# A change to a kernel

A Trainium2 kernel in Tile for eight cores. Each change is traced through the code before it is run; then its result is given, and at the end why.

## The inputs

From the reference program:

~~~python
D_MODEL = 1024
BATCH = 1
SEQ = 512
DEPTH = 2
GRID_W = 64
CTX_LEN = 256
FOUR_GROUPS = 4
FOUR_GROUP_W = D_MODEL // 16
FOUR_WIDTH = FOUR_GROUPS * FOUR_GROUP_W
RET_HEADS = 4
RET_HEAD_DIM = (3 * D_MODEL // 8) // 4
RET_WIDTH = RET_HEADS * RET_HEAD_DIM
NA_HEADS = 6
NA_HEAD_DIM = (3 * D_MODEL // 8) // 6
NA_WIDTH = NA_HEADS * NA_HEAD_DIM
PROJ_WIDTH = FOUR_WIDTH + 4 * RET_WIDTH + 3 * NA_WIDTH
SPLIT_IDX = (FOUR_WIDTH,
             FOUR_WIDTH + RET_WIDTH,
             FOUR_WIDTH + 2 * RET_WIDTH,
             FOUR_WIDTH + 3 * RET_WIDTH,
             FOUR_WIDTH + 4 * RET_WIDTH,
             FOUR_WIDTH + 4 * RET_WIDTH + NA_WIDTH,
             FOUR_WIDTH + 4 * RET_WIDTH + 2 * NA_WIDTH)
RET_CHUNK = 128
NA_WIN_ROWS = 8
NA_WIN_COLS = 16
NA_QBLOCK_COLS = 16
NA_KBLOCK_COLS = NA_QBLOCK_COLS + NA_WIN_COLS
D_FF = ((8 * D_MODEL // 3 + 255) // 256) * 256
ROPE_BASE = 10000.0
NORM_EPS = 1e-6
NEG_INF = -1e30
_drawn_inputs = setup_float32
def setup_float32(seed: int = 0) -> dict:
    key = jax.random.key(0)
    ks = jax.random.split(key, 20)
    nrm = lambda k, shape, s: jax.random.normal(k, shape, jnp.float32) * s
    gamma0 = 1.0 - 2.0 ** (-5.0 - np.arange(RET_HEADS))
    logit0 = jnp.asarray(np.log(gamma0 / (1.0 - gamma0)).astype(np.float32))
    return {
        "x": nrm(ks[0], (BATCH, SEQ, D_MODEL), 1.0),
        "c": nrm(ks[1], (BATCH, D_MODEL), 1.0),
        "ctx": nrm(ks[2], (BATCH, CTX_LEN, D_MODEL), 1.0),
        "c_ctx": nrm(ks[3], (D_MODEL,), 1.0),
        "w_ada": nrm(ks[4], (DEPTH, D_MODEL, 6 * D_MODEL), 0.5 * D_MODEL ** -0.5),
        "b_ada": nrm(ks[5], (DEPTH, 6 * D_MODEL), 0.01),
        "g_mix": 1.0 + nrm(ks[6], (DEPTH, D_MODEL), 0.05),
        "w_in": nrm(ks[7], (DEPTH, D_MODEL, PROJ_WIDTH), D_MODEL ** -0.5),
        "ret_decay_logit": logit0[None, None, :] + nrm(ks[8], (DEPTH, 2, RET_HEADS), 0.1),
        "ret_norm_g": 1.0 + nrm(ks[9], (DEPTH, RET_WIDTH), 0.05),
        "w_four": nrm(ks[10], (DEPTH, FOUR_WIDTH, FOUR_WIDTH), FOUR_WIDTH ** -0.5),
        "na_rpb": nrm(ks[11], (DEPTH, NA_HEADS, 2 * NA_WIN_ROWS - 1, 2 * NA_WIN_COLS - 1), 0.1),
        "w_out": nrm(ks[12], (DEPTH, D_MODEL, D_MODEL), D_MODEL ** -0.5),
        "g_ffn": 1.0 + nrm(ks[13], (DEPTH, D_MODEL), 0.05),
        "w1": nrm(ks[14], (DEPTH, D_MODEL, D_FF), D_MODEL ** -0.5),
        "w3": nrm(ks[15], (DEPTH, D_MODEL, D_FF), D_MODEL ** -0.5),
        "w2": nrm(ks[16], (DEPTH, D_FF, D_MODEL), D_FF ** -0.5),
        "g_final": 1.0 + nrm(ks[17], (D_MODEL,), 0.05),
    }
def setup_float32(seed=0):
    import zlib
    import numpy as np
    out = dict(_drawn_inputs(seed))
    spreads = {}
    factors = {'b_ada': 3.607, 'g_mix': 2.967, 'ret_norm_g': 6.584, 'na_rpb': 8.0, 'g_ffn': 6.245}
    for name, (base, spread) in spreads.items():
        noise = np.random.default_rng([zlib.crc32(name.encode()), seed]).standard_normal(out[name].shape)
        drawn = base * np.exp(spread * noise) if base else spread * noise
        out[name] = jnp.asarray(drawn.astype(out[name].dtype))
    for name, factor in factors.items():
        out[name] = (out[name] * factor).astype(out[name].dtype)
    return out
def setup_inputs():
    return {k: jnp.asarray(v).astype(jnp.bfloat16) for k, v in setup_float32(0).items()}
~~~

## The kernel

This version passes the check below.

~~~python
import numpy as np
import ml_dtypes
import concourse.bass as bass
from concourse import mybir
from concourse.expressions import s_assert_within, smax, smin
BF = mybir.dt.bfloat16
F32 = mybir.dt.float32
I32 = mybir.dt.int32
ACT = mybir.ActivationFunctionType
ALU = mybir.AluOpType
AX = mybir.AxisListType
G8 = [list(range(8))]
D = 1024
NEG = -1e30
EPS = 1e-6
KS = 96 ** -0.5
def input_shard_spec():
    c8 = ("core_a", "core_b", "hbm")
    return {
        "x": (None, None, c8),
        "ctx": (None, None, c8),
        "w_out": (None, None, c8),
        "w1": (None, None, c8),
        "w3": (None, None, c8),
        "w2": (None, c8, None),
        "g_mix": (None, c8),
        "g_ffn": (None, c8),
        "g_final": (c8,),
    }
def _tables():
    bf = ml_dtypes.bfloat16
    p = np.arange(128)
    ident = np.eye(128)
    tok = np.arange(512)
    nat = (tok % 8) * 64 + tok // 8
    row, col = nat // 64, nat % 64
    inv = 10000.0 ** (-np.arange(24) / 24.0)
    ar, ac = inv[:, None] * row[None], inv[:, None] * col[None]
    cos = np.zeros((128, 512)); sin = np.zeros((128, 512))
    cos[:96] = np.concatenate([np.cos(ar), np.cos(ar), np.cos(ac), np.cos(ac)])
    sin[:96] = np.concatenate([np.sin(ar), np.sin(ar), np.sin(ac), np.sin(ac)])
    perm = np.zeros((128, 128))
    for b in (0, 48):
        for i in range(24):
            perm[b + 24 + i, b + i] = -1.0
            perm[b + i, b + 24 + i] = 1.0
    w = np.arange(64)
    aw = 2 * np.pi * np.outer(w, w) / 64
    cw = np.zeros((128, 128))
    cw[:64, :64] = np.cos(aw); cw[:64, 64:] = -np.sin(aw)
    masks = []
    for j, c0 in ((0, 0), (1, 8), (3, 32)):
        cq = 16 * j + p // 8
        ws = np.clip(cq - 8, 0, 48)
        kc = c0 + np.arange(256) // 8
        masks.append((kc[None] >= ws[:, None]) & (kc[None] < ws[:, None] + 16))
    cb = np.concatenate([ident, perm, cw, cos, sin] + [np.where(m, 0.0, NEG) for m in masks], 1).astype(bf)
    nj = np.stack([nat[kb * 128 + p] for kb in range(4)], 1)
    lj = np.stack([p, p + 128], 1)
    m2 = np.stack([p < 64, p >= 64], 1)
    cf = np.concatenate([ident, nj, lj, m2], 1).astype(np.float32)
    def dft(n, pos):
        a = 2 * np.pi * ((pos[:, None] * pos[None]) % n) / n
        t = np.stack([np.cos(a), np.sin(a)], 1) / np.sqrt(n * 64.0)
        return np.ascontiguousarray(t.reshape(n // 128, 128, 2, n).transpose(1, 0, 2, 3)).astype(bf)
    return cb, cf, dft(512, nat), dft(256, np.arange(256))
def kernel(tc, ins, outs):
    nc = tc.nc
    pid = nc.partition_id()
    from contextlib import ExitStack
    es = ExitStack()
    with es:
        const = es.enter_context(tc.sbuf_pool(name="const", bufs=1))
        wp = es.enter_context(tc.sbuf_pool(name="wp", bufs=1))
        wk = es.enter_context(tc.sbuf_pool(name="wk", bufs=2))
        big = es.enter_context(tc.sbuf_pool(name="big", bufs=1))
        rxp = es.enter_context(tc.sbuf_pool(name="rxp", bufs=3))
        ps = es.enter_context(tc.psum_pool(name="ps", bufs=1))
        _body(tc, nc, ins, outs, pid, const, wp, wk, big, rxp, ps)
def _body(tc, nc, ins, outs, pid, const, wp, wk, big, rxp, ps):
    V, S, P, T = nc.vector, nc.scalar, nc.gpsimd, nc.tensor
    b4 = pid % 4
    isb = pid // 4
    bb = smax(pid, 4) - 4
    hs = bb + bb // 2
    qoff = smin(pid, 4) * 96 + isb * 1152 + hs * 64 + 256
    goff = smin(pid, 4) * 96 + bb * 64 + 1408 - isb * 1792
    qoff = s_assert_within(qoff, 256, 2048)[0]
    goff = s_assert_within(goff, 0, 1696)[0]
    hs = s_assert_within(hs, 0, 4)[0]
    cbn, cfn, dln, dcn = _tables()
    cb = const.tile([128, cbn.shape[1]], BF, name="cb")
    cf = const.tile([128, cfn.shape[1]], F32, name="cf")
    tdl = const.tile([128, 4, 2, 512], BF, name="tdl")
    tdc = const.tile([128, 2, 2, 256], BF, name="tdc")
    ident, perm, cw = cb[:, 0:128], cb[:, 128:256], cb[:, 256:384]
    cosT, sinT = cb[:, 384:896], cb[:, 896:1408]
    msk = lambda v: cb[:, 1408 + 256 * v:1664 + 256 * v]
    identf = cf[:, 0:128]
    nj = lambda kb: cf[:, 128 + kb:129 + kb]
    lj = lambda lb: cf[:, 132 + lb:133 + lb]
    hm = lambda h: cf[:, 134 + h:135 + h]
    onesb = const.tile([128, 128], BF, name="onesb")
    onesf = const.tile([128, 128], F32, name="onesf")
    V.memset(onesb[:], 1.0)
    V.memset(onesf[:], 1.0)
    prow = const.tile([14, 128], BF, name="prow")
    prow2 = const.tile([5, 128], BF, name="prow2")
    P.memset(prow2[:], 0.0)
    ld = nc.sync.dma_start
    la = nc.scalar.dma_start
    cbd = nc.inline_tensor(cbn, name="tab_cb")
    nc_cf = nc.inline_tensor(cfn, name="tab_cf")
    cv = const.tile([128, 2, 8], BF, name="cv")
    la(out=cv[:, 0, :], in_=ins["c"][0].rearrange("(p k) -> p k", k=8))
    la(out=cv[:, 1, :], in_=ins["c_ctx"][:].rearrange("(p k) -> p k", k=8))
    la(out=prow[0:12, :], in_=ins["b_ada"][:, :].rearrange("l (j n) -> (l j) n", j=6)[:, bass.ds(pid * 128, 128)])
    la(out=prow[12:14, :], in_=ins["g_mix"][:, :])
    wada = [wp.tile([128, 8, 6, 128], BF, name=f"wada{l}", tag="wada") for l in range(2)]
    def load_ada(l, j0, j1):
        src = ins["w_ada"][l].rearrange("(p k) (j n) -> p k j n", k=8, j=6)
        return [ld(out=wada[l][:, :, j, :], in_=src[:, :, j, bass.ds(pid * 128, 128)]) for j in range(j0, j1)]
    load_ada(0, 0, 2)
    xin = const.tile([128, 6, 128], BF, name="xin")
    ld(out=xin[:, 0:2, :], in_=ins["ctx"][0].rearrange("(t p) f -> p t f", p=128))
    ld(out=xin[:, 2:6, :], in_=ins["x"][0].rearrange("(t p) f -> p t f", p=128))
    csil = const.tile([128, 8, 2], BF, name="csil")
    cth = const.tile([128, 2, 8], F32, name="cth")
    S.activation(cth[:], cv[:], ACT.Tanh, scale=0.5)
    V.tensor_scalar(cth[:], cth[:], 0.5, 0.5, ALU.mult, ALU.add)
    V.tensor_tensor(csil[:], cth[:].rearrange("p v k -> p k v"), cv[:].rearrange("p v k -> p k v"), ALU.mult)
    la(out=cb[:, 0:128], in_=cbd[:, 0:128])
    la(out=cf[:, 128:], in_=nc_cf[:, 128:])
    dk = const.tile([128, 4], BF, name="dk")
    ld(out=dk[:].rearrange("p (l d) -> p l d", l=2),
       in_=ins["ret_decay_logit"][:, :, bass.ds(b4, 1)].rearrange("l d o -> o l d").broadcast_to([128, 2, 2]))
    ld(out=cf[:, 0:128], in_=nc_cf[:, 0:128])
    win = [wp.tile([128, 8, 4, 128], BF, name=f"win{l}", tag="win") for l in range(2)]
    wo = [wp.tile([128, 8, 128], BF, name=f"wo{l}") for l in range(2)]
    woh = [wp.tile([128, 2, 128], BF, name=f"woh{l}") for l in range(2)]
    wtop = [wp.tile([128, 2, 128], BF, name=f"wtop{l}") for l in range(2)]
    wf = [wp.tile([128, 2, 256], BF, name=f"wf{l}") for l in range(2)]
    w1 = [wp.tile([128, 8, 352], BF, name=f"w1{l}", tag="w1") for l in range(2)]
    w3 = [wp.tile([128, 8, 352], BF, name=f"w3{l}", tag="w3") for l in range(2)]
    w2 = [wp.tile([128, 3, 1024], BF, name=f"w2{l}", tag="w2") for l in range(2)]
    for l in range(2):
        P.memset(wo[l][64:128, 0:4, :], 0.0)
        P.memset(woh[l][:], 0.0)
    FULL, HALF = [0, 2, 3, 5], [1, 4]
    def load_win(l):
        v = ins["w_in"][l].rearrange("(k p) c -> p k c", p=128)
        r = [ld(out=win[l][:, :, j, :], in_=v[:, :, bass.ds(qoff + 384 * j, 128)]) for j in range(3)]
        return r + [ld(out=win[l][:, :, 3, :], in_=v[:, :, bass.ds(goff, 128)])]
    def load_wo(l):
        w = ins["w_out"][l]
        r = [ld(out=wo[l][0:96, 0:4, :], in_=w[256:640, :].rearrange("(h p) c -> p h c", p=96))]
        for i in range(4):
            r.append(ld(out=wo[l][0:64, 4 + i, :], in_=w[640 + 64 * FULL[i]:704 + 64 * FULL[i], :]))
        for i in range(2):
            r.append(ld(out=woh[l][0:64, i, :], in_=w[640 + 64 * HALF[i]:704 + 64 * HALF[i], :]))
        r.append(ld(out=wtop[l][:], in_=w[0:256, :].rearrange("(t p) c -> p t c", p=128)))
        r.append(ld(out=wf[l][:], in_=ins["w_four"][l].rearrange("(t p) c -> p t c", p=128)))
        return r
    erow = const.tile([128, 2, 2, 288], BF, name="erow")
    zer = const.tile([128, 288], BF, name="zer")
    P.memset(zer[:], 0.0)
    rown = nc.dram_tensor("rpbown", [2, 2, 15, 32], BF)
    rscr = [nc.dram_tensor(f"rpbscr{i}", [128, 288], BF) for i in range(4)]
    def rpb_spread():
        for i in range(4):
            ld(out=bass.AP(rscr[i], 1, [[2305, 16], [288, 8], [1, 256]]),
               in_=bass.AP(rown, i * 480 + 7 * 32, [[0, 16], [-32, 8], [1, 256]]))
    def rpb_fetch():
        for i in range(4):
            ld(out=erow[:, i // 2, i % 2, :], in_=rscr[i][:, :])
    load_win(0)
    ld(out=prow2[0:2, :], in_=ins["g_ffn"][:, :])
    ld(out=prow2[2:3, :], in_=ins["g_final"][:].unsqueeze(0))
    ld(out=prow2[3:5, 0:96], in_=ins["ret_norm_g"][:, bass.ds(b4 * 96, 96)])
    ld(out=rown[:, :, :, 31:32], in_=zer[0:60, 0:1])
    for l in range(2):
        ld(out=rown[l, :, :, 0:31], in_=ins["na_rpb"][l][bass.ds(hs, 2), :, :])
    for i in range(4):
        ld(out=rscr[i][:, :], in_=zer[:])
    rpb_spread()
    rpb_fetch()
    dep = mybir.DependencyInfo(mybir.DependencyClass.Sync, mybir.DependencyReason.DATA)
    def load_ffn(l, kk):
        v1, v3 = [ins[n][l].rearrange("(k p) c -> p k c", p=128) for n in ("w1", "w3")]
        q = [ld(out=w1[l][:, k:k + kk, :], in_=v1[:, k:k + kk, :]) for k in range(0, 8, kk)]
        q += [ld(out=w3[l][:, k:k + kk, :], in_=v3[:, k:k + kk, :]) for k in range(0, 8, kk)]
        q += [ld(out=w2[l][:, t, :], in_=ins["w2"][l][t * 128:(t + 1) * 128, :]) for t in range(2)]
        return q + [ld(out=w2[l][0:96, 2, :], in_=ins["w2"][l][256:352, :])]
    def pace(q, gate, n):
        for i, x in enumerate(q):
            tc.add_manual_dep(x.ins, (gate if i < n else q[i - n]).ins.name, dep, reason="pace")
    def late_loads(gate):
        q = [ld(out=cb[:, 128:], in_=cbd[:, 128:])]
        q.append(ld(out=tdc[:], in_=nc.inline_tensor(dcn, name="tab_dc")[:, :, :, :]))
        q += load_wo(0)
        q.append(ld(out=tdl[:], in_=nc.inline_tensor(dln, name="tab_dl")[:, :, :, :]))
        q += load_ada(0, 2, 6)
        q += load_ffn(0, 8)
        pace(q, gate, len(q))
    def paced_loads(gate):
        q = []
        hk = [slice(0, 4), slice(4, 8)]
        va = ins["w_ada"][1].rearrange("(p k) (j n) -> p k j n", k=8, j=6)
        vi = ins["w_in"][1].rearrange("(k p) c -> p k c", p=128)
        def ada_(*js):
            for j in js:
                for k in hk:
                    q.append(ld(out=wada[1][:, k, j, :], in_=va[:, k, j, bass.ds(pid * 128, 128)]))
        ada_(0, 1, 4, 5)
        for j in range(4):
            for k in hk:
                q.append(ld(out=win[1][:, k, j, :], in_=vi[:, k, bass.ds(goff if j == 3 else qoff + 384 * j, 128)]))
        ada_(2, 3)
        q.extend(load_wo(1))
        pace(q, gate, 2)
    lnk = const.tile([128, 1], F32, name="lnk")
    P.memset(lnk[:], float(np.log(KS)))
    rowp = const.tile([128, 512], F32, name="rowp")
    delta = const.tile([128, 1280], F32, name="delta")
    P.iota(rowp[:], [[1, 64], [64, 8]], base=0, channel_multiplier=0, allow_small_or_imprecise_dtypes=True)
    P.iota(delta[:, 0:896], [[1, 112], [64, 8]], base=-48, channel_multiplier=0, allow_small_or_imprecise_dtypes=True)
    P.iota(delta[:, 896:1280], [[1, 384]], base=-128, channel_multiplier=-1, allow_small_or_imprecise_dtypes=True)
    P.tensor_scalar(delta[:, 0:896], delta[:, 0:896], nj(0), None, ALU.subtract)
    Bp = [big.tile([128, 2, 3, 256], BF, name=f"Bp{l}") for l in range(2)]
    junk = const.tile([128, 1], F32, name="junk")
    def table(f, src):
        S.activation(junk[:], src, f)
    def mm(name="mm"):
        return ps.tile([128, 512], F32, name="pmm", tag="mm", bufs=3)
    def po():
        return ps.tile([128, 512], F32, name="pso", tag="o", bufs=3)
    def pt(dt=F32):
        n = 512 if dt == F32 else 1024
        return ps.tile([128, n], dt, name="pst", tag="t", bufs=2)
    mhalf = const.tile([128, 2], F32, name="mhalf")
    P.memset(mhalf[:], -0.5)
    def rsqrt(out, in_):
        P.tensor_tensor(out, in_, mhalf[:], ALU.pow)
    def rsqrt_v(out, x):
        y, a, t, m = [wk.tile([128, 2], I32 if i == 0 else F32, name=f"rq{i}", bufs=3)[:] for i in range(4)]
        V.tensor_scalar(y, x.bitcast(I32), -0.5, 1597463007.0, ALU.mult, ALU.add)
        yf = y.bitcast(F32)
        V.tensor_tensor(a, yf, yf, ALU.mult)
        V.tensor_scalar(m, yf, 0.375, None, ALU.mult)
        V.tensor_tensor(t, a, x, ALU.mult)
        V.scalar_tensor_tensor(a, t, -10.0 / 3.0, t, ALU.add, ALU.mult)
        V.scalar_tensor_tensor(out, a, 5.0, m, ALU.add, ALU.mult)
    trig = []
    def exchange(*xs):
        with tc.collective(replica_groups=G8, shared_outs=[x[1] for x in xs], sems=len(xs)) as cc:
            inc = []
            for (kind, dst, src, _), r in zip(xs, cc.sems):
                kw = {"repeat": "R p f -> S p R f"} if kind == "g" else {"rearrange": "R p S f -> S p R f"}
                inc.append(cc.remote_dma_broadcast_einops(dst, src, remote_sem=r, **kw))
                trig.append(cc.last_trigger)
            for (kind, dst, src, _), r, i in zip(xs, cc.sems, inc):
                cc.wait_inc(r, i, acquire=[dst])
        return [x[3] for x in xs]
    pp = const.tile([128, 24], F32, name="pp")
    tp = pt(BF)
    T.transpose(tp[:, 0:14], prow[:], ident[0:14, 0:14])
    V.tensor_copy(pp[:, 0:12], tp[:, 0:12])
    V.tensor_scalar(pp[:, 12:14], tp[:, 12:14], 32.0, None, ALU.mult)
    ada = [const.tile([128, 6, 2], F32, name=f"ada{l}") for l in range(2)]
    gsm = [const.tile([128, 2], F32, name=f"gsm{l}") for l in range(2)]
    gsf = [const.tile([128, 2], F32, name=f"gsf{l}") for l in range(2)]
    def do_ada(l, j0, j1):
        p = pt()
        for j in range(j0, j1):
            for k in range(8):
                T.matmul(p[:, 2 * j:2 * j + 2], lhsT=wada[l][:, k, j, :], rhs=csil[:, k, :], start=k == 0, stop=k == 7)
        for j in range(j0, j1):
            V.tensor_scalar(ada[l][:, j, :], p[:, 2 * j:2 * j + 2], pp[:, 6 * l + j:6 * l + j + 1], None, ALU.add)
        for (j, gs, gi) in ((1, gsm[l], 12 + l), (4, gsf[l], 14 + l)):
            if j0 <= j < j1:
                V.tensor_scalar(gs[:], ada[l][:, j, :], 1.0, pp[:, gi:gi + 1], ALU.add, ALU.mult)
    do_ada(0, 0, 2)
    xr = const.tile([128, 768], F32, name="xr")
    tx = pt(BF)
    for t in range(6):
        T.transpose(tx[:, t * 128:(t + 1) * 128], xin[:, t, :], ident)
    V.tensor_copy(xr[:, 0:256], tx[:, 0:256])
    for t in range(4):
        cp = V.tensor_copy if t < 2 else S.copy
        cp(xr[:, 256:768].rearrange("p (c r) -> p r c", r=8)[:, 2 * t:2 * t + 2, :],
                      tx[:, 256 + t * 128:384 + t * 128].rearrange("p (r c) -> p r c", r=2))
    CH = [(0, 1), (256, 0), (512, 0)]
    def warm(n, src=None):
        src = pays[2][:].bitcast(BF) if src is None else src
        w = pt()
        for i in range(n):
            T.matmul(w[:, 0:256], lhsT=onesb[:], rhs=src[:, 0:256], start=i == 0, stop=i == n - 1)
    def new_pay():
        return wk.tile([128, 131], F32, name="pay", bufs=3)
    last = []
    def prep_x(c, gs, sh, payf):
        c0, v = CH[c]
        x = xr[:, c0:c0 + 256]
        pay = payf[:].bitcast(BF)
        sq = wk.tile([128, 256], BF, name="sq")
        S.activation(sq[:], x, ACT.Square)
        V.tensor_scalar(pay[:, 0:256], x, gs[:, v:v + 1], None, ALU.mult)
        V.tensor_copy(pay[:, 256:258], sh)
        p = pt()
        for t in range(2):
            T.matmul(p[:, t:t + 1], lhsT=sq[:, t * 128:(t + 1) * 128], rhs=onesb[:, 0:1], start=True, stop=True)
        last.append(V.tensor_scalar(payf[:, 129:131], p[:, 0:2], D * EPS / 8, None, ALU.add))
    def xX(payf):
        rx = rxp.tile([128, 8, 131], F32, name="rx", bufs=4)
        return "g", rx[:], payf[:], rx
    def xM(c):
        rm = rxp.tile([128, 8, 384], BF, name="rm", bufs=2)
        return "g", rm[:], mixp[c][:], rm
    def xA(snd):
        rr = rxp.tile([128, 8, 256], BF, name="rr", bufs=2)
        return "a", rr[:], snd[:], rr
    def send_x(c, gs, sh):
        payf = new_pay()
        prep_x(c, gs, sh, payf)
        return exchange(xX(payf))[0]
    evac, mark, hold = [], [None], [None]
    def held(x):
        if hold[0] is not None:
            tc.add_manual_dep(x.ins, hold[0].ins.name, dep, reason="order")
        return x
    def stats(rxf, rsq=None, after=None):
        ss = wk.tile([128, 2], F32, name="ss")
        r = V.tensor_reduce(ss[:], rxf[:, :, 129:131].rearrange("p r t -> p t r"), AX.X, ALU.add)
        if after is not None:
            tc.add_manual_dep(r.ins, after.ins.name, dep, reason="order")
        rs = wk.tile([128, 2], F32, name="rs", bufs=4)
        (rsq or rsqrt)(rs[:], ss[:])
        dg = wk.tile([128, 256], F32, name="dg")
        for t in range(2):
            V.tensor_scalar(dg[:, t * 128:(t + 1) * 128], identf, rs[:, t:t + 1], None, ALU.mult)
        return rs, dg
    def spread(dg):
        p = pt()
        T.matmul(p[:, 0:256], lhsT=onesf[:], rhs=dg[:], start=True, stop=True)
        rb = wk.tile([128, 256], F32, name="rb", bufs=3)
        S.copy(rb[:], p[:, 0:256])
        return rb
    pays = [new_pay() for c in range(3)]
    for c in range(3):
        prep_x(c, gsm[0], ada[0][:, 0, :], pays[c])
    rx1 = exchange(*[xX(p) for p in pays])
    late_loads(trig[2])
    lgt = const.tile([128, 4], F32, name="lgt")
    nlg = const.tile([128, 4], F32, name="nlg")
    ksid = const.tile([128, 128], BF, name="ksid")
    tmp4 = const.tile([128, 4], F32, name="tmp4")
    lg4 = const.tile([128, 12], F32, name="lg4")
    EL = [big.tile([128, 1280 if l == 0 else 896], BF, name=f"EL{l}") for l in range(2)]
    Dx = [big.tile([128, 2, 512], BF, name=f"Dx{l}") for l in range(2)]
    def params():
        tp2 = pt(BF)
        T.transpose(tp2[:, 0:5], prow2[:], ident[0:5, 0:5])
        V.tensor_scalar(pp[:, 14:17], tp2[:, 0:3], 32.0, None, ALU.mult)
        V.tensor_scalar(pp[:, 17:19], tp2[:, 3:5], 0.5 * 96 ** 0.5, None, ALU.mult)
    def log_gamma():
        e, t, t2, q = tmp4, lg4[:, 0:4], lg4[:, 4:8], lg4[:, 8:12]
        V.tensor_scalar(e[:], dk[:], -1.0, None, ALU.mult)
        V.tensor_tensor(e[:], e[:], dk[:], ALU.min)
        S.activation(e[:], e[:], ACT.Exp)
        V.tensor_scalar(t, e[:], 2.0, None, ALU.add)
        V.reciprocal(t, t)
        V.tensor_tensor(t, t, e[:], ALU.mult)
        V.tensor_tensor(t2, t, t, ALU.mult)
        V.tensor_scalar(q, t2, 1.0 / 13, None, ALU.mult)
        for c in (11, 9, 7, 5, 3):
            V.scalar_tensor_tensor(q, q, 1.0 / c, t2, ALU.add, ALU.mult)
        V.scalar_tensor_tensor(q, q, 1.0, t, ALU.add, ALU.mult)
        V.tensor_scalar(lgt[:], dk[:], 0.0, None, ALU.min)
        V.scalar_tensor_tensor(lgt[:], q, -2.0, lgt[:], ALU.mult, ALU.add)
        V.tensor_scalar(nlg[:], lgt[:], -1.0, None, ALU.mult)
        V.tensor_scalar(ksid[:], ident, KS, None, ALU.mult)
    dsc = const.tile([2, 2, 6], F32, name="dsc")
    def decay_cols():
        for l in range(2):
            d = dsc[:, l, :]
            P.tensor_scalar(d[:, 4:5], lgt[0:2, 2 * l:2 * l + 1], identf[0:2, 0:1], None, ALU.mult)
            P.tensor_scalar(d[:, 5:6], lgt[0:2, 2 * l + 1:2 * l + 2], identf[0:2, 1:2], None, ALU.mult)
            P.tensor_tensor(d[:, 0:1], d[:, 4:5], d[:, 5:6], ALU.subtract)
            P.tensor_scalar(d[:, 1:2], d[:, 5:6], 512.0, None, ALU.mult)
            P.tensor_tensor(d[:, 2:3], d[:, 5:6], d[:, 4:5], ALU.subtract)
            P.tensor_scalar(d[:, 3:4], d[:, 4:5], 256.0, float(np.log(KS)), ALU.mult, ALU.add)
    a2s = [const.tile([128, 896], F32, name=f"da2{l}") for l in range(2)]
    def decay_ctx():
        a2 = wk.tile([128, 384], F32, name="da2", bufs=1)
        i = V.tensor_scalar(a2[:], delta[:, 896:1280], nlg[:, 1:2], None, ALU.mult)
        tc.add_manual_dep(i.ins, last[2].ins.name, dep, reason="order")
        V.scalar_tensor_tensor(a2[:], delta[:, 896:1280], lgt[:, 0:1], a2[:], ALU.mult, ALU.min)
        S.activation(EL[0][:, 896:1280], a2[:], ACT.Exp, bias=lnk[:])
        V.tensor_tensor(EL[0][:, 1024:1152], EL[0][:, 1024:1152], ksid[:], ALU.add)
    def decay_a(l):
        a2 = a2s[l]
        S.activation(a2[:], delta[:, 0:896], ACT.Copy, scale=nlg[:, 2 * l + 1:2 * l + 2])
        V.scalar_tensor_tensor(a2[:], delta[:, 0:896], lgt[:, 2 * l:2 * l + 1], a2[:], ALU.mult, ALU.min)
    def decay_b(l):
        er = wk.tile([2, 512], BF, name="de1", bufs=1)
        kk = wk.tile([2, 256], BF, name="de2", bufs=1)
        d = dsc[:, l, :]
        S.activation(er[:], rowp[0:2, :], ACT.Exp, bias=d[:, 1:2], scale=d[:, 0:1])
        S.activation(kk[:], delta[0:2, 1024:1280], ACT.Exp, bias=d[:, 3:4], scale=d[:, 2:3])
        S.activation(EL[l][:, 0:896], a2s[l][:], ACT.Exp, bias=lnk[:])
        P.tensor_tensor(EL[l][:, 384:512], EL[l][:, 384:512], ksid[:], ALU.add)
        for lb in range(2):
            p = po()
            T.matmul(p[:], lhsT=kk[:, lb * 128:(lb + 1) * 128], rhs=er[:], start=True, stop=True)
            V.tensor_copy(Dx[l][:, lb, :], p[:])
    def bias(l):
        for h in range(2):
            for v, off in ((0, 0), (1, -8), (2, -16)):
                e = erow[:, l, h, off + 16:off + 272].rearrange("p (r t) -> p t r", r=8)
                P.tensor_tensor(Bp[l][:, h, v, :].rearrange("p (t r) -> p t r", r=8), e,
                                msk(v).rearrange("p (t r) -> p t r", r=8), ALU.add)
    def fold(l):
        wft = wk.tile([128, 2, 256], BF, name="wft")
        tq = pt(BF)
        for i in range(2):
            for j in range(2):
                T.transpose(tq[:, (j * 2 + i) * 128:(j * 2 + i + 1) * 128], wf[l][:, i, j * 128:(j + 1) * 128], ident)
        V.tensor_copy(wft[:].rearrange("p j i -> p (j i)"), tq[:, 0:512])
        pf = mm()
        for g in range(4):
            for j in range(2):
                T.matmul(pf[64:128, g * 128:(g + 1) * 128], lhsT=wft[:, j, g * 64:(g + 1) * 64], rhs=wtop[l][:, j, :],
                         start=j == 0, stop=j == 1)
        V.tensor_copy(wo[l][64:128, 4:8, :].rearrange("p g c -> p (g c)"), pf[64:128, :])
    qT = big.tile([128, 768], BF, name="qT")
    kT = big.tile([128, 768], BF, name="kT")
    gT = big.tile([128, 768], BF, name="gT")
    vt = big.tile([128, 6, 130], BF, name="vt")
    P.memset(vt[:, :, 0:1], 0.0)
    P.memset(vt[:, :, 129:130], 0.0)
    mixp = [big.tile([128, 384], BF, name=f"mixp{c}") for c in range(3)]
    for c in range(3):
        P.memset(mixp[c][:], 0.0)
    bcol = [const.tile([128, 4, 2], F32, name=f"bcol{l}") for l in range(2)]
    vb = [const.tile([128, 2, 128], F32, name=f"vb{l}") for l in range(2)]
    dests = {0: qT, 1: kT, 3: gT}
    def inproj(l, c, rx, done):
        c0, v = CH[c]
        rs, dg = stats(rx, rsqrt_v if l == 0 else None, evac[-1] if l == 0 and c else None)
        rx = rx[:].bitcast(BF)
        js = [1] if (l == 1 and c == 0) else [1, 0, 3]
        pj = {}
        def group(j):
            n = 256 if j in done else 258
            p = pj[j] = mm()
            for k in range(8):
                T.matmul(p[:, 0:n], lhsT=win[l][:, k, j, :], rhs=rx[:, k, 0:n], start=k == 0, stop=k == 7)
            if j not in done:
                done.add(j)
                S.copy(bcol[l][:, j, :], p[:, 256:258])
        for j in js[:2]:
            group(j)
        rb = spread(dg)
        for j in js:
            if j not in pj:
                group(j)
            t = wk.tile([128, 256], F32, name="ipt")
            evac.append(V.tensor_tensor(t[:], pj[j][:, 0:256], rb[:], ALU.mult))
            S.activation(dests[j][:, c0:c0 + 256], t[:], ACT.Identity, bias=bcol[l][:, j, v:v + 1])
        if c == 0:
            p = mm()
            for vv in range(2):
                for k in range(8):
                    T.matmul(p[:, vv * 128:(vv + 1) * 128], lhsT=rx[:, k, 256 + vv:257 + vv].broadcast_to([128, 128]),
                             rhs=win[l][:, k, 2, :], start=k == 0, stop=k == 7)
            V.tensor_copy(vb[l][:].rearrange("p a b -> p (a b)"), p[:, 0:256])
        for t in range(2):
            p = mm()
            for k in range(8):
                T.matmul(p[:, 0:128], lhsT=rx[:, k, t * 128:(t + 1) * 128], rhs=win[l][:, k, 2, :], start=k == 0, stop=k == 7)
            mark[0] = V.scalar_tensor_tensor(vt[:, c0 // 128 + t, 1:129], p[:, 0:128], rs[:, t:t + 1], vb[l][:, v, :], ALU.mult, ALU.add)
    def rope(c):
        c0, q0 = c * 256, (c - 1) * 256
        for src, dst in ((kT, kr), (qT, qr)):
            p = po()
            held(T.matmul(p[0:96, 0:256], lhsT=perm[0:96, 0:96], rhs=src[0:96, c0:c0 + 256], start=True, stop=True))
            a = wk.tile([128, 256], BF, name="ra")
            b = wk.tile([128, 256], BF, name="rb2")
            held(V.tensor_tensor(a[0:96, :], src[0:96, c0:c0 + 256], cosT[0:96, q0:q0 + 256], ALU.mult))
            V.tensor_tensor(b[0:96, :], p[0:96, 0:256], sinT[0:96, q0:q0 + 256], ALU.mult)
            V.tensor_tensor(dst[0:96, q0:q0 + 256], a[0:96, :], b[0:96, :], ALU.add)
    qr = big.tile([128, 512], BF, name="qr")
    kr = big.tile([128, 512], BF, name="kr")
    def mixtiles():
        return {"W": wk.tile([128, 1536], BF, name="mW"), "sg": wk.tile([128, 256], BF, name="sg", bufs=3),
                "sm": wk.tile([128, 4], F32, name="msm", bufs=3), "on": wk.tile([128, 192], BF, name="mon", bufs=3)}
    def ret1(l, c, X):
        c0 = c * 256
        W = X["W"][:].rearrange("p (k f) -> p k f", f=256)
        if c:
            u = slice((c - 1) * 256, c * 256)
            keys = [(kT[0:96, lb * 128:(lb + 1) * 128], Dx[l][:, lb, u], lb) for lb in range(2)]
            keys += [(kr[0:96, kb * 128:(kb + 1) * 128], EL[l][:, 384 - 128 * kb + (c - 1) * 256:640 - 128 * kb + (c - 1) * 256], 2 + kb) for kb in range(4)]
            qq = qr[0:96, u]
        else:
            keys = [(kT[0:96, lb * 128:(lb + 1) * 128], EL[l][:, 1024 - 128 * lb:1280 - 128 * lb], lb) for lb in range(2)]
            qq = qT[0:96, 0:256]
        th = wk.tile([128, 256], BF, name="sgt")
        held(S.activation(th[0:96, :], gT[0:96, c0:c0 + 256], ACT.Tanh, scale=0.5))
        for n in range(0, len(keys), 2):
            p = po()
            i = keys[n][2]
            for m in range(2):
                held(T.matmul(p[:, m * 256:(m + 1) * 256], lhsT=keys[n + m][0], rhs=qq, start=True, stop=True))
            for m in range(2):
                V.tensor_tensor(W[:, i + m, :], p[:, m * 256:(m + 1) * 256], keys[n + m][1], ALU.mult)
        V.scalar_tensor_tensor(X["sg"][0:96, :], th[0:96, :], 1.0, gT[0:96, c0:c0 + 256], ALU.add, ALU.mult)
    def ret2(l, c, X):
        W = X["W"][:].rearrange("p (k f) -> p k f", f=256)
        nk = 6 if c else 2
        ss, rs = X["sm"][:, 0:2], X["sm"][:, 2:4]
        o = po()
        for t in range(2):
            for i in range(nk):
                T.matmul(o[:, t * 96:(t + 1) * 96], lhsT=W[:, i, t * 128:(t + 1) * 128], rhs=vt[:, i, 1:97],
                         start=i == 0, stop=i == nk - 1)
            j = wk.tile([128, 96], BF, name="rjunk")
            S.activation(j[:], o[:, t * 96:(t + 1) * 96], ACT.Square, accum_out=ss[:, t:t + 1])
        (V if c else P).tensor_scalar(ss, ss, 96 * EPS, None, ALU.add)
        (rsqrt_v if c else rsqrt)(rs, ss)
        for t in range(2):
            S.activation(X["on"][:, t * 96:(t + 1) * 96], o[:, t * 96:(t + 1) * 96], ACT.Copy, scale=rs[:, t:t + 1])
    def ret3(l, c, X):
        tq = pt(BF)
        for t in range(2):
            T.transpose(tq[0:96, t * 128:(t + 1) * 128], X["on"][:, t * 96:(t + 1) * 96], ident)
        V.scalar_tensor_tensor(mixp[c][0:96, 0:256], tq[0:96, 0:256],
                               pp[0:96, 17 + l:18 + l], X["sg"][0:96, :], ALU.mult, ALU.mult)
    PC = {0: [(2, 0, 128, 0), (3, 0, 128, 128)], 1: [(3, 0, 128, 64), (2, 64, 128, 0), (4, 0, 64, 192)],
          2: [(4, 0, 128, 64), (3, 64, 128, 0), (5, 0, 64, 192)], 3: [(4, 0, 128, 0), (5, 0, 128, 128)]}
    WS = {0: 0, 1: 64, 2: 192, 3: 256}
    qz = big.tile([128, 2, 768], BF, name="qz")
    def qsplit(c):
        for h in range(2):
            held(V.tensor_scalar(qz[:, h, c * 256:(c + 1) * 256], qT[:, c * 256:(c + 1) * 256], hm(h), 0.125, ALU.mult, ALU.mult))
    vx = big.tile([128, 2, 130], BF, name="vx")
    def vmix():
        for b in range(2):
            P.tensor_copy(vx[64:128, b, :], vt[64:128, 2 + b, :])
            P.tensor_copy(vx[0:64, b, :], vt[0:64, 4 + b, :])
    def units(c, par):
        return [(u, h, jj, 2 * (c - 1) + jj) for u, (h, jj) in enumerate(((par, 0), (par, 1), (1 - par, par)))]
    def pcs(c, j):
        if not c:
            return [(lb, 0, 128, lb * 128) for lb in range(2)]
        r = list(PC[j])
        r[1:1] = [(lb, 0, 128, 256 + lb * 128) for lb in range(2)]
        return r
    def na1(l, c, par, X):
        n = 256 if c else 0
        for u, h, jj, j in units(c, par):
            q = qz[:, h, c * 256 + jj * 128:c * 256 + (jj + 1) * 128]
            p = po()
            if c:
                var = {0: 0, 1: 1, 2: 1, 3: 2}[j]
                T.matmul(p[:, 0:256], lhsT=q, rhs=kT[:, 256 + WS[j]:512 + WS[j]], start=True, stop=False)
                T.matmul(p[:, 0:256], lhsT=ident, rhs=Bp[l][:, h, var, :], start=False, stop=True)
            T.matmul(p[:, n:n + 256], lhsT=q, rhs=kT[:, 0:256], start=True, stop=True)
            m = wk.tile([128, 1], F32, name="nm", bufs=3)
            V.tensor_reduce(m[:], p[:, 0:n + 256], AX.X, ALU.max, negate=True)
            S.activation(X["W"][:, u * 512:u * 512 + n + 256], p[:, 0:n + 256], ACT.Exp, bias=m[:], accum_out=X["sm"][:, u:u + 1])
    def na2(l, c, par, X, mid=()):
        n = 256 if c else 0
        o = po()
        rc = wk.tile([128, 4], F32, name="nrc")
        for u, h, jj, j in units(c, par):
            pieces = pcs(c, j)
            tq = pt(BF)
            for i, (vi, r0, r1, w) in enumerate(pieces):
                i = min(i, 3)
                T.transpose(tq[r0:r1, i * 128:(i + 1) * 128], X["W"][:, u * 512 + w:u * 512 + w + r1 - r0], ident)
            pT = wk.tile([128, 512], BF, name="npT", bufs=3)
            cp = S.copy if u == 1 else V.tensor_copy
            cp(pT[:, 0:n + 256], tq[:, 0:n + 256])
            vo = 1 + 64 * h
            if u < len(mid):
                mid[u]()
            np_ = min(len(pieces), 4)
            for i in range(np_):
                vv = vx[:, j - 1, vo:vo + 64] if pieces[i][1] else vt[:, pieces[i][0], vo:vo + 64]
                T.matmul(o[:, u * 64:(u + 1) * 64], lhsT=pT[:, i * 128:(i + 1) * 128], rhs=vv, start=i == 0, stop=i == np_ - 1)
            V.reciprocal(rc[:, u:u + 1], X["sm"][:, u:u + 1])
            V.tensor_scalar(X["on"][:, u * 64:(u + 1) * 64], o[:, u * 64:(u + 1) * 64], rc[:, u:u + 1], None, ALU.mult)
    def na3(l, c, par, X):
        tq = pt(BF)
        for u in range(3):
            T.transpose(tq[0:64, u * 128:(u + 1) * 128], X["on"][:, u * 64:(u + 1) * 64], ident)
        S.copy(mixp[c][0:64, 0:384], tq[0:64, 0:384])
    xc = big.tile([128, 6, 128], BF, name="xc")
    def four_a(c):
        p = po()
        for t in range(2):
            held(T.matmul(p[:, t * 128:(t + 1) * 128], lhsT=gT[:, c * 256 + t * 128:c * 256 + (t + 1) * 128], rhs=cw, start=True, stop=True))
        V.tensor_copy(xc[:, 2 * c:2 * c + 2, :].rearrange("p t f -> p (t f)"), p[:, 0:256])
    def four_b(c):
        for f in four_parts(c, 1):
            f()
    def four_parts(c, n):
        o = []
        ts = [(t, s) for t in range(4 if c else 2) for s in range(2)]
        def part(i):
            if i == 0:
                o.append(po())
            m = len(ts) // n
            for t, s in ts[i * m:(i + 1) * m]:
                tab = tdl[:, t, s, (c - 1) * 256:c * 256] if c else tdc[:, t, s, :]
                T.matmul(o[0][64:128, 0:256], lhsT=xc[:, (2 if c else 0) + t, s * 64:(s + 1) * 64], rhs=tab,
                         start=(t, s) == ts[0], stop=(t, s) == ts[-1])
            if i == n - 1:
                S.copy(mixp[c][64:128, 0:256], o[0][64:128, 0:256])
        return [lambda i=i: part(i) for i in range(n)]
    def arms(fa, fb):
        with tc.If(pid < 4) as cmp:
            fa()
        with cmp.Else():
            with tc.If(pid % 2 < 1) as cmp2:
                fb(0)
            with cmp2.Else():
                fb(1)
    def outproj(l, c, rm, payf):
        c0, v = CH[c]
        p = mm()
        for k in range(8):
            T.matmul(p[:, 0:256], lhsT=wo[l][:, k, :], rhs=rm[:, k, 0:256], start=k == 0, stop=False)
        for h in range(2):
            for par in range(2):
                T.matmul(p[:, par * 128:(par + 1) * 128], lhsT=woh[l][:, h, :], rhs=rm[:, 4 + 2 * h + par, 256:384],
                         start=False, stop=h == 1 and par == 1)
        x = xr[:, c0:c0 + 256]
        V.scalar_tensor_tensor(x, p[:, 0:256], ada[l][:, 2, v:v + 1], x, ALU.mult, ALU.add)
        prep_x(c, gsf[l], ada[l][:, 3, :], payf)
    fb = [const.tile([128, 6, 2], F32, name=f"fb{l}") for l in range(2)]
    MT = [(0, 128), (128, 128), (256, 96)]
    def up(l, c, rx, first, act):
        c0, v = CH[c]
        rs, dg = stats(rx)
        rx = rx[:].bitcast(BF)
        n = 258 if first else 256
        rb = None
        for m, (f0, fw) in enumerate(MT):
            pr = []
            for i, w in enumerate((w1[l], w3[l])):
                p = mm()
                for k in range(8):
                    T.matmul(p[0:fw, 0:n], lhsT=w[:, k, f0:f0 + fw], rhs=rx[:, k, 0:n], start=k == 0, stop=k == 7)
                if first:
                    S.copy(fb[l][0:fw, m * 2 + i, :], p[0:fw, 256:258])
                pr.append(p)
            rb = rb or spread(dg)
            t1 = wk.tile([128, 256], F32, name="t1")
            t3 = wk.tile([128, 256], F32, name="t3")
            s1 = wk.tile([128, 256], F32, name="s1")
            V.tensor_tensor(t1[0:fw, :], pr[0][0:fw, 0:256], rb[0:fw, :], ALU.mult)
            S.activation(s1[0:fw, :], t1[0:fw, :], ACT.Silu, bias=fb[l][0:fw, m * 2, v:v + 1])
            V.tensor_tensor(t3[0:fw, :], pr[1][0:fw, 0:256], rb[0:fw, :], ALU.mult)
            V.scalar_tensor_tensor(act[0:fw, m, :], t3[0:fw, :], fb[l][0:fw, m * 2 + 1, v:v + 1], s1[0:fw, :], ALU.add, ALU.mult)
    def down(l, act, snd):
        for s in range(0, 8, 2):
            p = mm()
            for e in range(2):
                for m, (f0, fw) in enumerate(MT):
                    T.matmul(p[:, e * 256:(e + 1) * 256], lhsT=w2[l][0:fw, m, (s + e) * 128:(s + e + 1) * 128],
                             rhs=act[0:fw, m, :], start=m == 0, stop=m == 2)
            S.copy(snd[:, s:s + 2, :].rearrange("p s f -> p (s f)"), p[:])
    def ffn_reduce(l, c, rr):
        c0, v = CH[c]
        p = mm()
        for k in range(8):
            T.matmul(p[:, 0:256], lhsT=ident, rhs=rr[:, k, :], start=k == 0, stop=k == 7)
        x = xr[:, c0:c0 + 256]
        V.scalar_tensor_tensor(x, p[:, 0:256], ada[l][:, 5, v:v + 1], x, ALU.mult, ALU.add)
    def final(c):
        c0, v = CH[c]
        x = xr[:, c0:c0 + 256]
        payf = new_pay()
        pay = payf[:].bitcast(BF)
        sq = wk.tile([128, 256], BF, name="sq")
        xg = wk.tile([128, 256], BF, name="xg")
        S.activation(sq[:], x, ACT.Square)
        V.tensor_scalar(xg[:], x, pp[:, 16:17], None, ALU.mult)
        p = pt()
        for t in range(2):
            T.matmul(p[:, t:t + 1], lhsT=sq[:, t * 128:(t + 1) * 128], rhs=onesb[:, 0:1], start=True, stop=True)
        V.tensor_scalar(payf[:, 128:130], p[:, 0:2], D * EPS / 8, None, ALU.add)
        tq = pt(BF)
        for t in range(2):
            T.transpose(tq[:, t * 128:(t + 1) * 128], xg[:, t * 128:(t + 1) * 128], ident)
        V.tensor_copy(pay[:, 0:256], tq[:, 0:256])
        rff = rxp.tile([128, 8, 131], F32, name="rx", bufs=4)
        exchange(("g", rff[:, :, 0:130], payf[:, 0:130], None))
        rf = rff[:].bitcast(BF)
        ss = wk.tile([128, 2], F32, name="ss")
        V.tensor_reduce(ss[:], rff[:, :, 128:130].rearrange("p r t -> p t r"), AX.X, ALU.add)
        rs = wk.tile([128, 2], F32, name="rs", bufs=4)
        rsqrt(rs[:], ss[:])
        ov = outs[0][0].rearrange("(r c) f -> c r f", r=8)
        for t in range(2):
            y = wk.tile([128, 1024], BF, name="y")
            src = rf[:, :, t * 128:(t + 1) * 128]
            V.tensor_scalar(y[:].rearrange("p (r f) -> p r f", r=8), src, rs[:, t:t + 1], None, ALU.mult)
            cc = (c0 - 256 + t * 128) // 8
            nc.sync.dma_start(out=ov[cc:cc + 16, :, :], in_=y[:])
    new_snd = lambda: wk.tile([128, 8, 256], BF, name="snd")
    new_act = lambda: wk.tile([128, 3, 256], BF, name="act")
    done = set()
    log_gamma()
    decay_cols()
    warm(20)
    with tc.If(pid < 4):
        decay_ctx()
        decay_a(0)
        decay_b(0)
    inproj(0, 0, rx1[0], done)
    inproj(0, 1, rx1[1], done)
    with tc.If(pid > 3):
        bias(0)
    inproj(0, 2, rx1[2], done)
    params()
    hold[0] = mark[0]
    X0, X1, X2 = mixtiles(), mixtiles(), None
    def stage(*fs):
        def fa():
            for k, l, c, X in fs:
                {1: ret1, 2: ret2, 3: ret3}[k](l, c, X)
        def fb(par):
            for k, l, c, X in fs:
                {1: na1, 2: na2, 3: na3}[k](l, c, par, X)
        return fa, fb
    def phase(fs, ea=None, eb=None, pa=None, pb=None):
        fa, fb = stage(*fs)
        def a():
            if pa:
                pa()
            fa()
            if ea:
                ea()
        def b(par):
            if pb:
                pb()
            fb(par)
            if eb:
                eb()
        arms(a, b)
    phase([(1, 0, 0, X0)], pb=lambda: qsplit(0), ea=lambda: (rope(1), rope(2)), eb=lambda: (four_a(0), qsplit(1)))
    hold[0] = None
    fold(0)
    phase([(2, 0, 0, X0), (1, 0, 1, X1)], eb=lambda: (four_b(0), qsplit(2), vmix(), bias(1)))
    X2 = mixtiles()
    do_ada(0, 2, 6)
    phase([(3, 0, 0, X0), (2, 0, 1, X1), (1, 0, 2, X2)], eb=lambda: (four_a(1), four_a(2)))
    (rm0,) = exchange(xM(0))
    pay0, pay1 = new_pay(), new_pay()
    outproj(0, 0, rm0, pay0)
    rx3 = {}
    (rx3[0],) = exchange(xX(pay0))
    paced_loads(trig[-1])
    phase([(3, 0, 1, X1), (2, 0, 2, X2)], ea=lambda: (decay_a(1), decay_b(1)), pb=lambda: four_b(1))
    (rm1,) = exchange(xM(1))
    act0, snd0 = new_act(), new_snd()
    table(ACT.Silu, mixp[1][:, 0:1])
    up(0, 0, rx3[0], True, act0)
    phase([(3, 0, 2, X2)], eb=lambda: four_b(2))
    (rm2,) = exchange(xM(2))
    outproj(0, 1, rm1, pay1)
    (rx3[1],) = exchange(xX(pay1))
    down(0, act0, snd0)
    (rr0,) = exchange(xA(snd0))
    pay2, payn = new_pay(), new_pay()
    outproj(0, 2, rm2, pay2)
    (rx3[2],) = exchange(xX(pay2))
    act1, snd1 = new_act(), new_snd()
    up(0, 1, rx3[1], False, act1)
    do_ada(1, 0, 2)
    do_ada(1, 4, 6)
    ffn_reduce(0, 0, rr0)
    prep_x(0, gsm[1], ada[1][:, 0, :], payn)
    down(0, act1, snd1)
    rx1 = {}
    rx1[0], rr1 = exchange(xX(payn), xA(snd1))
    act2, snd2 = new_act(), new_snd()
    up(0, 2, rx3[2], False, act2)
    ffn_reduce(0, 1, rr1)
    pay1 = new_pay()
    prep_x(1, gsm[1], ada[1][:, 0, :], pay1)
    down(0, act2, snd2)
    rx1[1], rr2 = exchange(xX(pay1), xA(snd2))
    done = set()
    inproj(1, 0, rx1[0], done)
    do_ada(1, 2, 4)
    fold(1)
    table(ACT.Exp, vb[1][:, 0, 0:1])
    ffn_reduce(0, 2, rr2)
    rx1[2] = send_x(2, gsm[1], ada[1][:, 0, :])
    pace(load_ffn(1, 4), trig[-1], 2)
    inproj(1, 1, rx1[1], done)
    arms(lambda: rope(1), lambda par: (qsplit(1), four_a(1)))
    inproj(1, 2, rx1[2], done)
    X1, X2 = mixtiles(), mixtiles()
    def mix_a():
        rope(2)
        ret1(1, 1, X1)
        ret2(1, 1, X1)
        ret1(1, 2, X2)
        ret3(1, 1, X1)
    def mix_b(par):
        na1(1, 1, par, X1)
        qsplit(2)
        vmix()
        four_a(2)
        na2(1, 1, par, X1, four_parts(1, 2))
        na3(1, 1, par, X1)
        na1(1, 2, par, X2)
    arms(mix_a, mix_b)
    (rm1,) = exchange(xM(1))
    phase([(2, 1, 2, X2)], eb=lambda: four_b(2))
    phase([(3, 1, 2, X2)])
    (rm2,) = exchange(xM(2))
    table(ACT.Silu, mixp[2][:, 0:1])
    pay1, pay2 = new_pay(), new_pay()
    outproj(1, 1, rm1, pay1)
    (rx3[1],) = exchange(xX(pay1))
    warm(8, pay1[:].bitcast(BF))
    outproj(1, 2, rm2, pay2)
    (rx3[2],) = exchange(xX(pay2))
    act1, act2, snd1, snd2 = new_act(), new_act(), new_snd(), new_snd()
    up(1, 1, rx3[1], True, act1)
    down(1, act1, snd1)
    (rr1,) = exchange(xA(snd1))
    up(1, 2, rx3[2], False, act2)
    ffn_reduce(1, 1, rr1)
    final(1)
    down(1, act2, snd2)
    (rr2,) = exchange(xA(snd2))
    ffn_reduce(1, 2, rr2)
    final(2)
~~~

## The check

Each version is built for the chip and then run in the instruction-level simulator with its race detector on. The run must end, and the outputs must be finite and agree with the reference within bounds. A version can fail by a data race, a semaphore race, a deadlock, NaN or inf, wrong values, a read of memory that it has not written, or a refusal by the build. The simulator fills memory that was never written with NaN and refuses most reads of bytes that still belong to an earlier tile. Tile gives a tile its slot at its first write; tiles of one tag take their slots in the order in which the code first writes them, while other ready work may be reordered; a deadlock over slots is found when the kernel is built.

## Change 1, to the kernel above

~~~diff
--- before.py
+++ after.py
@@ -727,7 +727,7 @@
     inproj(0, 2, rx1[2], done)
     params()
     hold[0] = mark[0]
-    X0, X1, X2 = mixtiles(), mixtiles(), None
+    X0, X1 = mixtiles(), mixtiles()
     def stage(*fs):
         def fa():
             for k, l, c, X in fs:
@@ -751,26 +751,60 @@
             if eb:
                 eb()
         arms(a, b)
-    phase([(1, 0, 0, X0)], pb=lambda: qsplit(0), ea=lambda: (rope(1), rope(2)), eb=lambda: (four_a(0), qsplit(1)))
+    X2 = mixtiles()
+    def mix0_a():
+        ret1(0, 0, X0)
+        rope(1)
+        ret2(0, 0, X0)
+        rope(2)
+        ret1(0, 1, X1)
+        ret3(0, 0, X0)
+    def mix0_b(par):
+        qsplit(0)
+        na1(0, 0, par, X0)
+        four_a(0)
+        qsplit(1)
+        vmix()
+        bias(1)
+        na2(0, 0, par, X0, four_parts(0, 2))
+        na3(0, 0, par, X0)
+        na1(0, 1, par, X1)
+    def mix1_a():
+        ret2(0, 1, X1)
+        ret3(0, 1, X1)
+    def mix1_b(par):
+        four_a(1)
+        na2(0, 1, par, X1, four_parts(1, 2))
+        na3(0, 1, par, X1)
+    def mix2_a():
+        ret1(0, 2, X2)
+        ret2(0, 2, X2)
+        ret3(0, 2, X2)
+        decay_a(1)
+        decay_b(1)
+    def mix2_b(par):
+        qsplit(2)
+        na1(0, 2, par, X2)
+        four_a(2)
+        na2(0, 2, par, X2, four_parts(2, 2))
+        na3(0, 2, par, X2)
+    arms(mix0_a, mix0_b)
     hold[0] = None
+    (rm0,) = exchange(xM(0))
     fold(0)
-    phase([(2, 0, 0, X0), (1, 0, 1, X1)], eb=lambda: (four_b(0), qsplit(2), vmix(), bias(1)))
-    X2 = mixtiles()
     do_ada(0, 2, 6)
-    phase([(3, 0, 0, X0), (2, 0, 1, X1), (1, 0, 2, X2)], eb=lambda: (four_a(1), four_a(2)))
-    (rm0,) = exchange(xM(0))
+    arms(mix1_a, mix1_b)
+    (rm1,) = exchange(xM(1))
     pay0, pay1 = new_pay(), new_pay()
     outproj(0, 0, rm0, pay0)
     rx3 = {}
     (rx3[0],) = exchange(xX(pay0))
     paced_loads(trig[-1])
-    phase([(3, 0, 1, X1), (2, 0, 2, X2)], ea=lambda: (decay_a(1), decay_b(1)), pb=lambda: four_b(1))
-    (rm1,) = exchange(xM(1))
+    arms(mix2_a, mix2_b)
+    (rm2,) = exchange(xM(2))
     act0, snd0 = new_act(), new_snd()
     table(ACT.Silu, mixp[1][:, 0:1])
     up(0, 0, rx3[0], True, act0)
-    phase([(3, 0, 2, X2)], eb=lambda: four_b(2))
-    (rm2,) = exchange(xM(2))
     outproj(0, 1, rm1, pay1)
     (rx3[1],) = exchange(xX(pay1))
     down(0, act0, snd0)
~~~

### Trace

**1. The diff, hunk by hunk.**
- Hunk 1: `X0, X1, X2 = mixtiles(), mixtiles(), None` becomes two `mixtiles()` calls. Tags `mW` (two slots), `sg`, `msm`, `mon` (three each).
- Hunk 2, head: `X2 = mixtiles()` now precedes the first arms. New functions `mix0_a/b`, `mix1_a/b` and `mix2_a/b` replace five `phase` calls. They touch PSUM tags `o` and `t`, and tiles `qz`, `vx`, `Bp1`, `xc`, `qr`, `kr`, `mixp0..2`.
- Hunk 2, middle: `exchange(xM(0))` precedes `fold(0)`, and `exchange(xM(1))` precedes `outproj(0, 0, rm0, pay0)`. Tag `rm`, two slots.
- Hunk 2, tail: `exchange(xM(2))` precedes `up(0, 0, ...)`. `four_b(c)` gives way to `four_parts(c, 2)` run inside `na2`.

**2. Slots of the mix tiles.** Can three W tiles in two slots lock up? X0's W is first written in mix0 (`ret1(0, 0, X0)` or `na1(0, 0, par, X0)`) and X1's W later in mix0. X2's W is first written in mix2 (`ret1(0, 2, X2)` or `na1(0, 2, par, X2)`). X0's W is last read by `ret2(0, 0, X0)` or `na2(0, 0, ...)`, both in mix0. The early `tile()` call takes no slot, so X2 takes X0's slot after a release that depends on nothing later. `sg`, `msm` and `mon` have a slot for each of the three. No cycle here.

**3. Retention arms (pid < 4).** Does each read find its writer?
- `ret1(0, 0, X0)` uses `kT`, `qT` and `EL0[:, 896:1280]`, written by `inproj` and `decay_ctx`.
- `ret1(0, 1, X1)` reads `kr[0:96, kb*128:(kb+1)*128]` for kb 0..3, that is columns 0..511. `rope(1)` writes 0..255 and `rope(2)` writes 256..511, and both stand before it in `mix0_a`.
- `ret1(0, 2, X2)` reads `qr[0:96, 256:512]`, from the same `rope(2)`.
- `ret3` needs `pp[:, 17]`, written by `params()` ahead of the arms.
- `mix2_a` ends with `decay_a(1)` and `decay_b(1)`; their inputs `nlg`, `lgt`, `dsc` and `delta` were written long before, and layer 1 reads `EL1` and `Dx1` later.

This side is sound.

**4. Attention reads in the other arms.**
- `na1(0, 0)` reads `qz` columns 0..255, from `qsplit(0)`.
- `na1(0, 1)` reads `qz` 256..511 from `qsplit(1)`, `kT` (from `inproj`) and `Bp0` (from `bias(0)`).
- `na2(0, 1)` reads `vx`, which `vmix()` filled in `mix0_b` from `vt` blocks 2..5, all written by the three `inproj` calls.
- `na1(0, 2)` reads `qz` 512..767, from `qsplit(2)` just before it.
- `bias(1)` writes `Bp1`, which only layer 1 reads.

The attention operands all have their writers.

**5. The Fourier parts, c = 0.** `four_parts(0, 2)`: `ts` is (0,0),(0,1),(1,0),(1,1), m = 2. Part 0 reads `xc` block 0, part 1 reads block 1, through `xc[:, (2 if c else 0) + t, ...]`. `four_a(0)` writes `xc[:, 0:2, :]` earlier in `mix0_b`. In `na2`, `if u < len(mid): mid[u]()` runs both parts at u = 0 and u = 1, and the second copies to `mixp[0][64:128, 0:256]`. That is complete before `exchange(xM(0))`.

**6. The Fourier parts, c = 1.** Do `mix1_b`'s parts find all of `xc`? `four_parts(1, 2)` has t = 0..3, s = 0..1, so eight pairs and m = 4.
- Part 0 runs t = 0 and 1, reading `xc` blocks 2 and 3.
- Part 1 runs t = 2 and 3, reading `xc` blocks 4 and 5.

The writers are `V.tensor_copy(xc[:, 2 * c:2 * c + 2, :]...)`: `four_a(0)` gives blocks 0..1, `four_a(1)` gives 2..3, `four_a(2)` gives 4..5. In `mix1_b` only `four_a(1)` precedes `na2(0, 1, par, X1, four_parts(1, 2))`. `four_a(2)` stands in `mix2_b`, a later `If` block. The removed code had `eb=lambda: (four_a(1), four_a(2))` in one phase and `four_b(1)` in a later one, so both halves were there.

Could anything else have filled blocks 4..5? `xc` is allocated once in pool `big` with no memset, and this is layer 0, so no earlier layer wrote it. Could the scheduler pull `four_a(2)` forward? Instructions inside an `If` are not interleaved with those outside it, and the traced order makes the later write wait for the read. So on every core with pid >= 4, at u = 1 of `na2`, the matmul
`T.matmul(o[0][64:128, 0:256], lhsT=xc[:, ... + t, ...], rhs=tab, ...)`
takes as `lhsT` 64 columns of a block that nothing has written. That memory is NaN in the simulator. The DFT spans all 512 positions, so every output column of the group would be poisoned, then `mixp[1]` and `rm1`. The read precedes any NaN in a result.

**7. The same for c = 2.** `mix2_b` has `four_a(2)` before `four_parts(2, 2)`, and blocks 2..3 remain from `mix1_b`. It would be whole.

**8. PSUM slots.** Tag `o` has three banks. During `na2`, `o` and the Fourier accumulator are live, with no third `po()` until `na1` or `four_a` outside. Tag `t` has two, one `tq` per unit, each emptied by the copy. The Fourier accumulator is first written at u = 0 before `na2`'s `o`, and neither waits on the other. No lock.

**9. Exchange order and receive slots.** Order: xM(0), xM(1), xX(pay0), xM(2), the same on all cores because every `exchange` is outside the arms. `rm0` and `rm1` fill the two `rm` slots. `outproj(0, 0, rm0, pay0)` reads `rm0` before `exchange(xM(2))` needs that slot. `outproj(0, 1, rm1, pay1)` and `outproj(0, 2, rm2, pay2)` follow. `outproj` 0 needs `fold(0)` and `do_ada(0, 2, 6)`, both ahead of it. Nothing hangs.

**10. Weighing.** One fault stands, certain on every schedule for the four attention cores: `mix1_b` reads `xc[:, 4:6, :]` before `four_a(2)` has ever run. No slot deadlock or illegal operand was found ahead of it. NaN in the outputs would be the consequence, but the unwritten read is met first. The forecast is a failure by a read of never-written memory, with NaN as the next most likely label.

Verdict before the run: it reads memory that it has not written, or goes out of bounds (chance of passing: 3 in 100).

### Result

The version read memory that it had not written, or went out of bounds.

~~~text
concourse.bass_interp.WorkerFailure: Worker process crashed during simulation: 6 (exit code 1), 7 (exit code 1), 8 (exit code 1)
Worker 6 raised RuntimeError: Attempt to read data for sbuf tensor xc_346 (id: 90) accessed memory that's uninitialized
(The other workers' errors are in this exception's `raised`, and on stderr.)
~~~

## Trying a fix

Step 6 found this. The message's `xc_346` is the tile `xc`, whose blocks 4 and 5 part 1 of `four_parts(1, 2)` reads in `mix1_b`; worker 6 is on the attention side. `four_a(2)` must therefore move from `mix2_b` to before that `na2`.

~~~diff
--- before.py
+++ after.py
@@ -775,4 +775,5 @@
     def mix1_b(par):
         four_a(1)
+        four_a(2)
         na2(0, 1, par, X1, four_parts(1, 2))
         na3(0, 1, par, X1)
@@ -786,5 +787,4 @@
         qsplit(2)
         na1(0, 2, par, X2)
-        four_a(2)
         na2(0, 2, par, X2, four_parts(2, 2))
         na3(0, 2, par, X2)
~~~

`inproj(0, 2, ...)` fills `gT` before all arms, so `four_a(2)` can run in `mix1_b`; blocks 2 to 5 are then written before both parts, and they remain for `four_parts(2, 2)`. Its one `po()` tile is released by the copy into `xc` before `na2` needs two of the three banks. The remaining risk is a fault hidden behind the first, in the earlier exchanges of `xM(1)` and `xM(2)`. It looks small, since `rm0` is read before its slot is reused. Chance of passing: 88 in 100.

The patched version passed the check.

The pass confirms that `xc` blocks 4 and 5 lacked a writer before part 1 of `four_parts(1, 2)`, and that no second fault stood behind it in the simulator; the patched version was not run on a chip. The patch cures the fault and keeps the new arms and exchange order. It gives up only the late place of `four_a(2)`. The removal from `mix2_b` was not tested alone; by the code, a second call there would only recompute the same blocks.

## Why change 1 failed

The rule comes from the code: the Fourier sum for either latent chunk contracts over all four latent blocks, so both transforms must be traced before either sum. The original kernel ran `four_a(1), four_a(2)` in one phase and `four_b(1)` in a later one. A chip would be affected too: by the code's order stale SBUF bytes enter `mixp[1]`, giving wrong values (not run).

The trace in hindsight. Step 6 decided it, and its count of pairs and blocks holds. Step 7 rightly finds `four_parts(2, 2)` whole.

Step 8 is true of `na2`: two `po()` tiles, the Fourier one written first, and one `tq` per unit. It does not mention the `pt(BF)` that `na3` takes; that one follows the three units, so the conclusion stands.

The patched version keeps the new mix-tile and exchange order and moves only the call `four_a(2)`, its `po()` included, so its pass bears out steps 2, 8 and 9 in the build and the simulator.

To carry over. When calls are regrouped into new arms, list for each consumer every block its loop reads, and check that each block's producer is traced earlier; here a sum for one chunk also needs the other chunk's transform.
